# A change to a kernel

A Trainium2 kernel in raw Bass. Each change is traced through the code before it is run; then its result is given, and at the end why.

## The inputs

From the reference program:

~~~python
D_MODEL = 1024
BATCH = 1
SEQ = 512
DEPTH = 1
CHUNK = 64
Q_BLOCK = 128
EPS = 1e-6
H_A = 4
DH_A = 64
W_A = H_A * 2 * DH_A
H_B = 8
DH_B = 64
W_B = H_B * DH_B
H_I = 4
D_I = 64
TOPK_MAX = 256
N_MEM = 256
H_X = 4
DH_X = D_MODEL // H_X
N_GROUPS = 4
EXP_PER_GROUP = 8
N_EXPERTS = N_GROUPS * EXP_PER_GROUP
TOP_K_INNER = 2
D_EXPERT = 512
MOE_BLOCK = 256
IN_WIDTHS = (H_A * 2 * DH_A, H_A * 2 * DH_A, H_A * 2 * DH_A, H_B * DH_B, DH_B, DH_B, H_I * D_I, D_I, H_I)
D_IN = sum(IN_WIDTHS)
IN_SPLITS = tuple(sum(IN_WIDTHS[:i + 1]) for i in range(len(IN_WIDTHS) - 1))
kernel_name = "hybrid_diff_dsa_hiermoe_block"
_drawn_inputs = setup_inputs
def setup_inputs(seed: int = 0) -> dict:
    key = jax.random.key(seed)
    ks = jax.random.split(key, 32)
    def nrm(k, shape, scale):
        return jax.random.normal(k, shape, jnp.float32) * scale
    def gain(k, shape):
        return 1.0 + 0.02 * jax.random.normal(k, shape, jnp.float32)
    L, D = DEPTH, D_MODEL
    return {
        "x": nrm(ks[0], (BATCH, SEQ, D), 1.0),
        "mem": nrm(ks[1], (BATCH, N_MEM, D), 1.0),
        "mix_norm": gain(ks[2], (L, D)),
        "w_in": nrm(ks[3], (L, D, D_IN), D ** -0.5),
        "lam_q1": nrm(ks[4], (L, DH_A), 0.1),
        "lam_k1": nrm(ks[5], (L, DH_A), 0.1),
        "lam_q2": nrm(ks[6], (L, DH_A), 0.1),
        "lam_k2": nrm(ks[7], (L, DH_A), 0.1),
        "diff_subln": gain(ks[8], (L, 2 * DH_A)),
        "w_branch_a": nrm(ks[9], (L, W_A, D), W_A ** -0.5),
        "w_branch_b": nrm(ks[10], (L, W_B, D), W_B ** -0.5),
        "w_gate": nrm(ks[11], (L, D, 2 * D), D ** -0.5),
        "b_gate": nrm(ks[12], (L, 2 * D), 0.02),
        "w_out": nrm(ks[13], (L, D, D), D ** -0.5),
        "cross_norm": gain(ks[14], (L, D)),
        "mem_norm": gain(ks[15], (L, D)),
        "w_cq": nrm(ks[16], (L, D, D), D ** -0.5),
        "w_ckv": nrm(ks[17], (L, D, 2 * D), D ** -0.5),
        "w_co": nrm(ks[18], (L, D, D), D ** -0.5),
        "ffn_norm": gain(ks[19], (L, D)),
        "w_group": nrm(ks[20], (L, D, N_GROUPS), D ** -0.5),
        "b_group": nrm(ks[21], (L, N_GROUPS), 0.01),
        "w_router": nrm(ks[22], (L, D, N_EXPERTS), D ** -0.5),
        "b_router": nrm(ks[23], (L, N_EXPERTS), 0.01),
        "w1": nrm(ks[24], (L, N_EXPERTS, D, D_EXPERT), D ** -0.5),
        "w3": nrm(ks[25], (L, N_EXPERTS, D, D_EXPERT), D ** -0.5),
        "w2": nrm(ks[26], (L, N_EXPERTS, D_EXPERT, D), D_EXPERT ** -0.5),
        "final_norm": gain(ks[27], (D,)),
    }
def setup_inputs(seed=0):
    import zlib
    import numpy as np
    out = dict(_drawn_inputs(seed))
    spreads = {}
    factors = {'lam_q2': 2.759,
     'b_gate': 4.429,
     'cross_norm': 6.169,
     'mem_norm': 8.0,
     'b_group': 56.736,
     'b_router': 33.808,
     'final_norm': 9.706,
     'ffn_norm': 8.0}
    for name, (base, spread) in spreads.items():
        noise = np.random.default_rng([zlib.crc32(name.encode()), seed]).standard_normal(out[name].shape)
        drawn = base * np.exp(spread * noise) if base else spread * noise
        out[name] = __import__('jax').numpy.asarray(drawn.astype(out[name].dtype))
    for name, factor in factors.items():
        out[name] = (out[name] * factor).astype(out[name].dtype)
    return out
~~~

## The kernel

This version passes the check below. Parts that the changes do not touch are left out, as marked.

~~~python
import math
import concourse.bass as bass
from concourse import mybir
EPS = 1e-6
D = 1024
SEQ = 512
P = 128
KT = D // P
TT = SEQ // P
CHUNK = 64
H_A, DH_A = 4, 64
H_B, DH_B = 8, 64
# ... lines 13 to 19 left out
NE = NG * EPG
DE = 512
BLK = 64
TOPK = 2
MAX_OVER = SEQ * TOPK // (BLK + 1) + 1
N_BLOCKS = -(-(NE + MAX_OVER + 1) // 2) * 2
# ... lines 26 to 32 left out
def build(nc, x, mem, mix_norm, w_in, lam_q1, lam_k1, lam_q2, lam_k2, diff_subln, w_branch_a, w_branch_b,
          w_gate, b_gate, w_out, cross_norm, mem_norm, w_cq, w_ckv, w_co, ffn_norm, w_group, b_group,
          w_router, b_router, w1, w3, w2, final_norm, out):
    f32, f32r, bf16, i32 = mybir.dt.float32, mybir.dt.float32r, mybir.dt.bfloat16, mybir.dt.int32
    ACT, ALU, AX = mybir.ActivationFunctionType, mybir.AluOpType, mybir.AxisListType
    sbuf_at = [-(-nc.sbuf_base // 32) * 32]
    def region(nbytes):
        start = sbuf_at[0]
        sbuf_at[0] += -(-nbytes // 32) * 32
        return start
    def at(name, shape, dtype, start, offset=0):
        return nc.alloc_sbuf_tensor_at(name, shape, dtype, offset=start + offset)
    KB = 1024
    R_RAW = region(48 * KB)
    R_W = region(32 * KB)
    R_A = region(32 * KB)
# ... lines 49 to 54 stand in the diff
    wlo = [at(f"wlo{s}", [P, WCH], f32r, R_W, 16 * KB + 8 * KB * s) for s in range(2)]
    E_SLOTS = [R_RAW + 24 * KB, R_A, R_A + 8 * KB, R_RAW + 32 * KB, R_RAW + 40 * KB, R_RAW, R_RAW + 8 * KB,
               R_RAW + 16 * KB, R_W, R_W + 8 * KB, R_W + 16 * KB, R_B + 16 * KB, R_B + 24 * KB]
    H_SLOTS = [R_B, R_B + 8 * KB, R_W + 24 * KB, R_A + 16 * KB, R_A + 24 * KB]
    NS, NHS = len(E_SLOTS), len(H_SLOTS)
    eraw = [at(f"eraw{s}", [P, WCH], f32, a) for s, a in enumerate(E_SLOTS)]
    elo = [at(f"elo{s}", [P, WCH], f32r, a) for s, a in enumerate(E_SLOTS)]
    ehi = [at(f"ehi{s}", [P, WCH], f32r, a) for s, a in enumerate(H_SLOTS)]
# ... lines 63 to 96 left out
    gain_o = at("gain_o", [P, D], f32, R_C, 4 * KB)
# ... lines 98 to 114 left out
    Us = at("Us", [P, DE], f32, R_C, 34 * KB)
    Ys = at("Ys", [P, D], f32, R_C)
# ... lines 117 to 133 stand in the diff
            n *= s
        t = at(name, shape, dtype, R_S, small_at[0])
# ... lines 136 to 148 stand in the diff
    nw = small("nw", [P, 16])
    vv = small("vv", [P, 16])
    sqr = small("sqr", [P, 16])
    nmax = small("nmax", [P, 3, 4])
    ssum = small("ssum", [P, 3, 4])
    rsum = small("rsum", [P, 3, 4])
# ... lines 155 to 160 stand in the diff
    lamp = at("lamp", [P, 2, DH_A], f32, R_RAW, 36 * KB)
    rt_at = [0]
# ... lines 163 to 173 left out
    r_oh = [rview(TT, NE), rview(TT, NE)]
    r_gmax, r_m1, r_m2, r_least, r_gsum, r_e2, r_d2 = (rview(TT) for _ in range(7))
# ... lines 176 to 182 left out
    yslots = nc.dram_tensor("yslots", (N_BLOCKS * BLK, D), f32).ap()
    ps = [nc.alloc_psum_tensor(f"ps{b}", [P, 512], f32) for b in range(8)]
# ... lines 185 to 224 left out
    for n, (_, parts) in enumerate(chunks):
# ... lines 226 to 232 left out
    UNITS = A_UNITS + B_UNITS
# ... lines 234 to 280 left out
    for u in range(len(UNITS)):
# ... lines 282 to 284 left out
        if u + 3 < len(UNITS):
            _, qt, _ = UNITS[u + 3]
# ... lines 287 to 358 left out
    sem = nc.alloc_semaphore
# ... lines 360 to 362 left out
    e_loaded = [sem(f"e_loaded{s}") for s in range(NS)]
# ... lines 364 to 368 left out
    n_sum, n_mean, n_root, n_out = (sem(n) for n in ("norm_sum", "norm_mean", "norm_root", "norm_out"))
# ... lines 370 to 372 left out
    sig_done, mg_sum, mg_high, mg_low = sem("sig_done"), sem("mg_sum"), sem("mg_high"), sem("mg_low")
    cmax_done, cfin_done = sem("cmax_done"), sem("cfin_done")
    onehots, route_in, route_exp = sem("onehots"), sem("route_in"), sem("route_exp")
    slots_done = sem("slots_done")
    scattered = sem("scattered")
    dve_chain, act_chain, pool_chain = sem("dve_chain"), sem("act_chain"), sem("pool_chain")
    blk_loaded, xt_done, xs_hi, xs_lo = sem("blk_loaded"), sem("xt_done"), sem("xs_hi"), sem("xs_lo")
    e_whi, e_wlo, e_wused = sem("e_whi"), sem("e_wlo"), sem("e_wused")
    gs_done, us_done, gt_done, ut_done = sem("gs_done"), sem("us_done"), sem("gt_done"), sem("ut_done")
    gsum_done, sg_done, gg_done, usum_done = sem("gsum_done"), sem("sg_done"), sem("gg_done"), sem("usum_done")
    ht_done, hh_done, hl_done, pads_done = sem("ht_done"), sem("hh_done"), sem("hl_done"), sem("pads_done")
    ys_done = sem("ys_done")
# ... lines 385 to 390 stand in the diff
    for name, tiles in (("x", TT), ("ya", 1), ("mem", MT), ("h1", TT), ("h2", TT), ("out", TT)):
        NORM_NO[name] = len(NORMS) + 1 + (TT - 1 if name == "out" else 0)
        NORMS[name] = tiles
        OUT_UPTO[name] = sum(NORMS.values())
        SUM_UPTO[name] = sum(n for a, n in NORMS.items() if a != "ya")
# ... lines 396 to 418 left out
    SEQ_W = []
    for e in range(NE):
        SEQ_W += [(e, 0), (e, 1), (e, 2)] + ([(e - 1, 4)] if e else []) + [(e, 3)] + ([(e - 1, 5)] if e else [])
    SEQ_W += [(NE - 1, 4), (NE - 1, 5)]
    W_AT = {ec: n for n, ec in enumerate(SEQ_W)}
# ... lines 424 to 429 stand in the diff
    def expert_src(e, c):
        v = (w1v, w3v, w2v)[c // 2]
        if isinstance(e, int):
            return v[e, c % 2]
        return v[bass.ds(e, 1), c % 2].rearrange("e p k n -> (e p) k n")
# ... lines 435 to 438 left out
    def rows_of(slots, i):
        if isinstance(i, int):
            return slots[i * BLK:(i + 1) * BLK, :]
        return slots[bass.ds(i * BLK, BLK), :]
# ... lines 443 to 451 stand in the diff
        def _(sp):
            sp.dma_start(crows[0:8, :], mix_norm[0].rearrange("(k p) -> k p", p=P)).then_inc(in_loaded, 16)
            sp.dma_start(crows[8:16, :], cross_norm[0].rearrange("(k p) -> k p", p=P)).then_inc(in_loaded, 16)
            sp.dma_start(crows[16:24, :], mem_norm[0].rearrange("(k p) -> k p", p=P)).then_inc(in_loaded, 16)
            sp.dma_start(crows[24:40, :], b_gate[0].rearrange("(k p) -> k p", p=P)).then_inc(in_loaded, 16)
            sp.dma_start(crows[40:41, :], diff_subln).then_inc(in_loaded, 16)
            for i, v in enumerate((lam_q1, lam_k1, lam_q2, lam_k2)):
                sp.dma_start(lamr[:, i, :], v[0, :].partition_broadcast(P)).then_inc(in_loaded, 16)
            def load_chunk(n):
                if n >= RING:
                    sp.wait_ge(w_lo, n - RING + 1)
                ncol, parts = chunks[n]
                dst = raw[n % RING][:, 0:chunk_cols(n)].rearrange("p (k n) -> p k n", n=ncol)
                for src, k0, k1, c0, nc_ in parts:
# ... lines 466 to 472 stand in the diff
                    sp.wait_ge(bank_full[b], n + 1)
                    sp.dma_start(gain_f[:, :], ffn_norm[0, :].partition_broadcast(P)).then_inc(gain_loaded, 16)
                    sp.dma_start(gain_o[:, :], final_norm.partition_broadcast(P)).then_inc(gain_loaded, 16)
                    sp.dma_start(wr[:, :, 0:NG], w_group[0].rearrange("(k p) n -> p k n", p=P)).then_inc(gain_loaded, 16)
                    sp.dma_start(wr[:, :, NG:], w_router[0].rearrange("(k p) n -> p k n", p=P)).then_inc(gain_loaded, 16)
                    sp.dma_start(rt[:, 0:NG], b_group[0, :].partition_broadcast(P)).then_inc(gain_loaded, 16)
                    sp.dma_start(rt[:, NG:NG + NE], b_router[0, :].partition_broadcast(P)).then_inc(gain_loaded, 16)
# ... lines 480 to 487 left out
                elif s == ("norm", "h1"):
                    b, n = use["av", len(UNITS) - 1]
                    sp.wait_ge(bank_full[b], n + 1)
                    load_expert(0)
                elif s == ("cscore", H_X - 1):
                    b, n = use["fm", CH_CQ[-1], 1]
                    sp.wait_ge(bank_full[b], n + 1)
                    load_expert(1)
                    load_expert(2)
            for n in range(5, 5 + RING):
                sp.wait_ge(w_lo, [c for c in range(NCH) if c % RING == n - 5][-1] + 1)
                load_expert(n)
            b, n = use["tm", CH_CO[1], TT - 1]
            sp.wait_ge(bank_full[b], n + 1)
# ... lines 502 to 508 stand in the diff
            with sp.If(n_over > 0):
                with sp.Fori(NE, n_over + NE) as i:
                    e = sp.value_load(over_i[0:1, bass.ds(i - (NE - 1), 1)], min_val=0, max_val=NE - 1)
                    sp.wait_ge(e_wused, len(SEQ_W))
                    sp.wait_ge(over_pe, i * 4 - (NE * 4 - 1))
                    for c in range(6):
                        sp.dma_start(chunk_view(c, c), expert_src(e, c)).then_inc(over_loaded, 16)
                    sp.dma_start(blk[0:BLK, :], rows_of(xslots, i)).then_inc(over_loaded, 16)
            for t in range(TT):
                sp.wait_ge(n_out, OUT_UPTO["h2"] + t + 1)
                sp.dma_start(out[0, P * t:P * t + P, :], h[:, t, :]).then_inc(out_done, 16)
            sp.wait_ge(out_done, 16 * TT)
        @block.gpsimd
        def _(pool):
            links = [0]
            def link(ins):
                links[0] += 1
                ins.then_inc(pool_chain, 1)
                pool.wait_ge(pool_chain, links[0])
            link(pool.memset(ident[:, :], 0.0))
            link(pool.affine_select(out=ident[:, :], in_=ident[:, :], compare_op=ALU.not_equal, fill=1.0,
                                    base=0, pattern=[[-1, P]], channel_multiplier=1))
            link(pool.memset(zero[:, :], 0.0))
            pool.iota(dist[:, :], pattern=[[-1, SEQ]], base=SEQ - P, channel_multiplier=1,
                      allow_small_or_imprecise_dtypes=True).then_inc(const_done, 1)
            pool.wait_ge(raw_loaded[CH_G[2] % RING], raw_need[CH_G[2]])
            pool.dma_start(xslots.rearrange("(p a) (b n) -> p (a b) n", p=P, n=256),
                           zero[:, :].rearrange("p (o n) -> p o n", o=1).to_broadcast([P, N_BLOCKS * BLK * 4 // P, 256])
                           ).then_inc(zeroed, 16)
            pool.dma_start(yslots[NE * BLK:, :].rearrange("(p a) (b n) -> p (a b) n", p=P, n=256),
                           zero[:, :].rearrange("p (o n) -> p o n", o=1).to_broadcast([P, (N_BLOCKS - NE) * BLK * 4 // P, 256])
                           ).then_inc(zeroed, 16)
            b, n = use[("yT", "b", 3)]
            pool.wait_ge(bank_free[b], n + 1)
            pool.dma_start(h[:, :, :], x[0].rearrange("(t p) n -> p t n", p=P)).then_inc(h_loaded, 16)
            pool.wait_ge(mg_low, len(MERGES))
# ... lines 545 to 548 left out
            link(pool.affine_select(out=tri[:, :], in_=ones[:, :], compare_op=ALU.is_gt, fill=0.0,
                                    base=0, pattern=[[1, P]], channel_multiplier=-1))
            pool.iota(rt[:, 64:64 + NE], pattern=[[1, NE]], base=0, channel_multiplier=0,
                      allow_small_or_imprecise_dtypes=True).then_inc(const_done, 1)
            pool.wait_ge(zeroed, 32)
            for k in range(TOPK):
                pool.wait_ge(slots_done, k + 1)
                for t in range(TT):
                    pool.indirect_dma_start(
                        out=xslots, out_offset=bass.IndirectOffsetOnAxis(ap=slot_i[:, k, t:t + 1], axis=0),
                        in_=xf[:, t, :], in_offset=None).then_inc(scattered, 16)
            pool.wait_ge(scattered, 16 * TOPK * TT)
            pool.dma_start(blk[:, :], xslots[0:2 * BLK, :]).then_inc(blk_loaded, 16)
# ... lines 562 to 577 stand in the diff
                b, n = use[key]
                act.wait_ge(bank_full[b], n + 1)
                return ps[b]
# ... lines 581 to 585 left out
            def root(name, cols_):
                act.wait_ge(n_mean, NORM_NO[name])
                act.activation(sqr[:, 0:cols_], vv[:, 0:cols_], ACT.Sqrt).then_inc(n_root, 1)
            def root_of_tile(name, t):
                act.wait_ge(n_mean, NORM_NO[name] + t)
                act.activation(sqr[:, t:t + 1], vv[:, t:t + 1], ACT.Sqrt).then_inc(n_root, 1)
            def norm(name):
# ... lines 593 to 596 left out
                for t in range(NORMS[name]):
                    if first + t:
                        act.wait_ge(n_sum, first + t)
# ... lines 600 to 604 left out
                    act.activation((junk_c if name == "h2" else junk_raw)[:, :], src[:, t, :], ACT.Square,
                                   accum_out=ss[:, t:t + 1]).then_inc(n_sum, 1)
                    if name == "h2":
                        root_of_tile(name, t)
                if name != "h2":
                    root(name, NORMS[name])
# ... lines 611 to 617 stand in the diff
                kind = s[0]
                if kind == "cols":
                    p = tile_of(*s)
                    act.activation(cols[:, 0:40], p[:, 0:40], ACT.Copy)
                    act.activation(cols[:, 40:41], p[:, 40:41], ACT.Copy, scale=1.0 - LAMBDA_INIT).then_inc(freed(*s), 1)
# ... lines 623 to 650 left out
                elif kind == "fT":
                    _, t, half = s
# ... lines 653 to 711 left out
                elif kind == "exp":
                    u = s[1]
                    _, qt, _ = UNITS[u]
# ... lines 715 to 719 left out
                elif kind == "tr":
                    u = s[1]
                    br, qt, _ = UNITS[u]
# ... lines 723 to 785 left out
            def output(p):
                act.wait_ge(e_wused, W_AT[2 * p + 1, 5] + 1)
                if p:
                    act.wait_ge(y_stored, 16 * p)
                for n in (0, 1):
                    ins = act.activation(Ys[:, 512 * n:512 * n + 512], ps[4 + n][:, :], ACT.Copy)
                ins.then_inc(ys_done, 1)
                act.wait_ge(ys_done, p + 1)
                act.dma_start(yslots[2 * BLK * p:2 * BLK * (p + 1), :], Ys[:, :]).then_inc(y_stored, 16)
            def body(e):
# ... lines 796 to 805 left out
                if e:
                    act.wait_ge(gg_done, e)
# ... lines 808 to 810 left out
                act.wait_ge(e_wused, W_AT[e, 3] + 1)
                if e:
# ... lines 813 to 818 stand in the diff
                    act.wait_ge(ht_done, e + 1)
                    if e:
                        act.wait_ge(e_wused, W_AT[e - 2, 4] + 1)
                    act.activation(HTh[:, :, 0, :], Hraw[:, :, :], ACT.Copy).then_inc(hh_done, 1)
            rows_hi(0)
            for m in (0, 1):
                z = zero[:, 0:(2 + 2 * m) * BLK].rearrange("p (f n) -> p f n", n=BLK)
                act.activation(HTr[m][:, :, 1 - m, :], z, ACT.Copy).then_inc(pads_done, 1)
                if m == 0:
                    act.activation(HTh[:, :, 1, :], z, ACT.Copy)
                    act.activation(HTl[:, :, 1, :], z, ACT.Copy)
            act.wait_ge(scattered, 16 * TOPK * TT)
            for j in range(FIRST_SPLITS, NHS):
# ... lines 832 to 838 stand in the diff
                    act.wait_ge(over_pe, i * 4 - (NE * 4 - 2))
                    for half in (0, 1):
                        ins = act.activation(XTo[:, 4 * half:4 * half + 4, :],
                                             ps[7 * half][:, 0:4 * BLK].rearrange("p (k n) -> p k n", n=BLK), ACT.Copy)
                    ins.then_inc(over_act, 1)
                    act.wait_ge(over_pe, i * 4 - (NE * 4 - 3))
                    act.activation(Gs[0:BLK, :], ps[1][0:BLK, :], ACT.Copy)
                    act.activation(Us[0:BLK, :], ps[2][0:BLK, :], ACT.Copy).then_inc(over_act, 1)
                    act.wait_ge(over_pe, i * 4 - (NE * 4 - 4))
# ... lines 848 to 864 stand in the diff
            def link(ins):
                links[0] += 1
                ins.then_inc(dve_chain, 1)
                dve.wait_ge(dve_chain, links[0])
# ... lines 869 to 877 left out
            def inverse_root(name, n, c, step=0):
                v, r, w = vv[:, c], rs[:, c], nw[:, c]
                if name != "x" and step == 0:
                    dve.wait_ge(n_out, OUT_UPTO[name] - NORMS[name])
                dve.tensor_scalar(v, ss[:, c], 1.0 / n, EPS, ALU.mult, ALU.add).then_inc(n_mean, 1)
                dve.wait_ge(n_root, NORM_NO[name] + step)
                link(dve.reciprocal(r, sqr[:, c]))
                link(dve.tensor_tensor(w, r, r, ALU.mult))
                link(dve.tensor_tensor(w, w, v, ALU.mult))
                link(dve.tensor_scalar(w, w, -0.5, 1.5, ALU.mult, ALU.add))
                link(dve.tensor_tensor(r, r, w, ALU.mult))
            def norm(name):
                dve.wait_ge(n_sum, SUM_UPTO[name])
                inverse_root(name, D, slice(0, NORMS[name]))
                for t in range(NORMS[name]):
# ... lines 893 to 899 left out
                    ins.then_inc(n_out, 1)
            def norm_of_tile(name, t):
                dve.wait_ge(n_sum, SUM_UPTO[name] - TT + t + 1)
                inverse_root(name, D, slice(t, t + 1), t)
                dst, gain = (xf, gain_f) if name == "h2" else (h, gain_o)
                dve.scalar_tensor_tensor(dst[:, t, :], h[:, t, :], rs[:, t:t + 1], gain[:, :],
                                         ALU.mult, ALU.mult).then_inc(n_out, 1)
# ... lines 907 to 913 stand in the diff
                if kind == "norm" and s[1] != "h2":
                    norm(s[1])
                elif kind == "lambda":
                    dve.wait_ge(in_loaded, 16 * 9)
                    link(dve.tensor_tensor(lamp[:, :, :], lamr[:, 0:4:2, :], lamr[:, 1:4:2, :], ALU.mult))
                    dve.tensor_reduce(neglam[:, 2:4], lamp[:, :, :], AX.X, ALU.add).then_inc(lam_sum, 1)
# ... lines 920 to 931 left out
                elif kind in ("xT", "mT", "cT"):
                    k = s[1]
                    ncol = N_MEM if kind == "mT" else SEQ
                    lo, hi, g0 = {"xT": (xT_lo, xT_hi, 0), "mT": (mT_lo, mT_hi, 16), "cT": (cT_lo, cT_hi, 8)}[kind]
# ... lines 936 to 983 left out
                elif kind == "fin":
                    u = s[1]
                    br, qt, _ = UNITS[u]
# ... lines 987 to 1033 left out
                            norm_of_tile("h2", t - 1)
                    if what == "co1":
                        norm_of_tile("h2", TT - 1)
# ... lines 1037 to 1107 left out
            link(dve.tensor_tensor(r_tmp, r_tmp, r_first.unsqueeze(1).to_broadcast([P, TT, NE]), ALU.add))
            for k in range(TOPK):
                link(dve.tensor_tensor(r_oh[k], r_oh[k], r_tmp, ALU.mult))
# ... lines 1111 to 1116 stand in the diff
            link(dve.tensor_reduce(r_list[:, 1:], r_cmp, AX.X, ALU.add))
# ... lines 1118 to 1123 stand in the diff
            def rows_lo(p):
                dve.wait_ge(xs_hi, p + 1)
# ... lines 1126 to 1129 left out
                ins.then_inc(xs_lo, 1)
            def sum_halves(dst, bank, act_done, done, e):
                dve.wait_ge(act_done, e + 1)
                if e:
                    dve.wait_ge(gt_done if dst is Gs else ut_done, e)
                dve.tensor_tensor(dst[0:BLK, :], ps[bank][0:BLK, :], dst[BLK:P, :], ALU.add).then_inc(done, 1)
# ... lines 1136 to 1141 stand in the diff
                next_lo(e + 1, 2)
# ... lines 1143 to 1149 stand in the diff
                u = ps[6][:, 0:4 * BLK].rearrange("p (f n) -> p f n", n=BLK)
                if e >= 2:
                    dve.wait_ge(e_wused, W_AT[e - 2, 5] + 1)
                if e % 2 == 0:
# ... lines 1154 to 1156 left out
                    dve.tensor_tensor(HTr[0][:, :, 0, :], u[:, 2:4, :], gg[:, 2:4, :], ALU.mult).then_inc(ht_done, 1)
                else:
                    dve.tensor_tensor(HTr[1][:, :, 1, :], u, gg[:, :, :], ALU.mult).then_inc(ht_done, 1)
                next_lo(e + 1, 3)
                if e % 2 == 0:
# ... lines 1162 to 1173 stand in the diff
                    dve.wait_ge(over_act, i * 4 - (NE * 4 - 3))
                    dve.tensor_tensor(gg[:, :, :], ps[3][:, 0:4 * BLK].rearrange("p (f n) -> p f n", n=BLK),
                                      sg[:, :, :], ALU.mult).then_inc(over_dve, 1)
# ... lines 1177 to 1192 stand in the diff
                b, n = use[key]
                if n:
# ... lines 1195 to 1208 left out
            for s in steps:
# ... lines 1210 to 1214 left out
                elif kind == "fT":
                    _, t, half = s
                    pe.wait_ge(n_out, OUT_UPTO["h1"] + t + 1)
                    o = opened(*s)
                    for k in range(4):
                        kk = 4 * half + k
# ... lines 1221 to 1279 left out
                elif kind == "tm":
                    _, n, what, half = s
# ... lines 1282 to 1291 left out
                    for t in range(MT if what[:2] == "vc" else TT):
                        o = opened("tm", n, t) if half == 0 else ps[use[("tm", n, t)][0]]
                        a = slice(P * t, P * t + P)
                        for k in range(4):
                            kk = 4 * half + k
# ... lines 1297 to 1324 left out
                elif kind == "tr":
                    u = s[1]
                    br, qt, _ = UNITS[u]
# ... lines 1328 to 1347 left out
                elif kind == "merge":
                    _, n, j = s
# ... lines 1350 to 1426 left out
            def transpose_rows(p):
                pe.wait_ge(blk_loaded, 16 * (p + 1))
                if p:
                    pe.wait_ge(xs_lo, p)
                for k in range(KT):
                    ins = pe.transpose(ps[7 * (k // 4)][:, P * (k % 4):P * (k % 4) + P], blk[:, row_tile(k)], ident[:, :])
# ... lines 1433 to 1439 stand in the diff
                    v = slice(512 * k, 512 * k + 512)
                    pe.matmul(ps[1 + c // 2][:, :], a, hi[:, v], start=(kk == 0), stop=False)
                    ins = pe.matmul(ps[1 + c // 2][:, :], a, lo[:, v], start=False, stop=(kk == KT - 1))
                ins.then_inc(e_wused, 1)
# ... lines 1444 to 1449 left out
            def down_split(e):
                pe.wait_ge(e_wlo, SPLIT_AT[e, 4] + 1)
# ... lines 1452 to 1458 stand in the diff
                        ins = product(ps[4 + n][:, :], flat(HTh, f), flat(HTl, f), hi[:, v], lo[:, v], f == 0, False)
                ins.then_inc(e_wused, 1)
            def down_raw(e, c):
                n_ = W_AT[e, c]
                pe.wait_ge(*loaded(n_))
                pe.wait_ge(ht_done, e + 1)
# ... lines 1465 to 1471 stand in the diff
                if (e, c) in SPLIT_AT:
                    down_split(e)
                else:
                    down_raw(e, c)
            def body(e):
                if e % 2 == 0:
                    pe.wait_ge(xs_lo, e // 2 + 1)
# ... lines 1479 to 1482 left out
                if e:
                    pe.wait_ge(usum_done, e)
                up(e, 2)
                if e:
                    down(e - 1, 4)
                    pe.wait_ge(gg_done, e)
# ... lines 1489 to 1491 left out
                if e:
                    down(e - 1, 5)
# ... lines 1494 to 1499 stand in the diff
                if bank_uses[b]:
                    pe.wait_ge(bank_free[b], bank_uses[b])
# ... lines 1502 to 1504 left out
            down(NE - 1, 4)
            down(NE - 1, 5)
# ... lines 1507 to 1513 stand in the diff
                        ins = pe.matmul(ps[7 * (k // 4)][:, BLK * (k % 4):BLK * (k % 4) + BLK], blk[0:BLK, row_tile(k)],
                                        ident[0:BLK, 0:BLK], start=True, stop=True)
                    ins.then_inc(over_pe, 1)
                    pe.wait_ge(over_act, i * 4 - (NE * 4 - 1))
                    for c in range(4):
                        for k in range(4):
                            kk = 4 * (c % 2) + k
                            ins = pe.matmul(ps[1 + c // 2][0:BLK, :], XTo[:, kk, :], eraw[c][:, 512 * k:512 * k + 512],
                                            start=(kk == 0), stop=(kk == KT - 1))
                    ins.then_inc(over_pe, 1)
                    pe.wait_ge(over_act, i * 4 - (NE * 4 - 2))
                    for src, bank in ((Gs, 3), (Us, 6)):
# ... lines 1526 to 1528 left out
                    ins.then_inc(over_pe, 1)
                    pe.wait_ge(over_dve, i * 2 - (NE * 2 - 2))
                    for ff in range(4):
                        for n in (0, 1):
                            ins = pe.matmul(ps[4 + n][0:BLK, :], HTo[:, ff, :],
# ... lines 1534 to 1539 stand in the diff
def kernel(**inputs):
    import numpy as np
# ... lines 1542 to 1552 left out
~~~

## The check

Each version is built for the chip and then run in the instruction-level simulator with its race detector on. The run must end, and the outputs must be finite and agree with the reference within bounds. A version can fail by a data race, a semaphore race, a deadlock, NaN or inf, wrong values, a read of memory that it has not written, or a refusal by the build. The simulator fills memory that was never written with NaN and refuses most reads of bytes that still belong to an earlier tile.

## Change 1, to the kernel above

~~~diff
--- before.py
+++ after.py
@@ -49,6 +49,9 @@
     R_B = region(32 * KB)
     R_C = region(41 * KB)
     R_H = region(16 * KB)
+    R_S = region(8 * KB - 1200)
+    WORK1, DIST, ZERO = R_S, R_S + KB, R_S + 3 * KB
+    small_at = [4 * KB]
     WCH = 2048
     raw = [at(f"raw{s}", [P, WCH], f32, R_RAW, 8 * KB * s) for s in range(3)]
     whi = [at(f"whi{s}", [P, WCH], f32r, R_W, 8 * KB * s) for s in range(2)]
@@ -117,17 +120,21 @@
     HTr = [at("HTr0", [P, 2, 2, BLK], f32, R_C, 36 * KB), at("HTr1", [P, 4, 2, BLK], f32, R_C, 38 * KB)]
     HTh = at("HTh", [P, 2, 2, BLK], f32r, R_C, 37 * KB)
     HTl = at("HTl", [P, 2, 2, BLK], f32r, R_C, 23 * KB)
+    GT = at("GT", [P, SEQ], f32, DIST)
+    lane = at("lane", [P, P], f32, WORK1)
+    term = at("term", [P, P], f32, WORK1, 512)
+    slot_f = at("slot_f", [P, TOPK, TT], f32, R_C, 22 * KB + 512)
+    oh = [at("oh0", [P, 2, P], f32, R_C, 40 * KB), at("oh1", [P, 2, P], f32, ZERO)]
     XTo = at("XTo", [P, KT, BLK], f32, R_C, 24 * KB)
     HTo = at("HTo", [P, 4, BLK], f32, R_C, 8 * KB)
     gath = at("gath", [P, TOPK * TT, D], f32, R_B)
+    Yo = at("Yo", [BLK, D], f32, R_C, 28 * KB)
     sbuf = [[at(f"s{a}{m}", [P, SEQ], f32, R_RAW, (32, 36, 24)[a] * KB + 2 * KB * m) for m in (0, 1)]
             for a in range(3)]
     pT = [[at(f"pT{a}{m}", [P, TT, P], f32, R_RAW, (40, 28)[a] * KB + 2 * KB * m) for m in (0, 1)]
           for a in (0, 1)]
     cp = at("cp", [P, 2, TT, N_MEM], f32, R_RAW, 32 * KB)
     cpT = at("cpT", [P, MT, SEQ], f32, R_RAW, 40 * KB)
-    R_S = region(8 * KB - 1200)
-    small_at = [0]
     def small(name, shape, dtype=f32):
         n = 4
         for s in shape[1:]:
@@ -136,13 +143,13 @@
         small_at[0] += -(-n // 32) * 32
         assert small_at[0] <= 8 * KB - 1200, small_at
         return t
-    work = [None, small("work1", [P, 256]), at("work2", [P, 384], f32, R_RAW, 44 * KB),
+    work = [None, at("work1", [P, 256], f32, WORK1), at("work2", [P, 384], f32, R_RAW, 44 * KB),
             at("work3", [P, 512], f32, R_RAW, 46 * KB)]
-    dist = small("dist", [P, SEQ])
+    dist = at("dist", [P, SEQ], f32, DIST)
     ident = small("ident", [P, P])
     cols = small("cols", [P, 41])
     wi = small("wi", [P, TT, H_I])
-    zero = small("zero", [P, 256])
+    zero = at("zero", [P, 256], f32, ZERO)
     neglam = small("neglam", [P, 4])
     ss = small("ss", [P, 16])
     rs = small("rs", [P, 16])
@@ -155,6 +162,7 @@
     top8 = small("top8", [P, 8])
     g12 = small("g12", [P, TOPK, TT])
     slot_i = small("slot_i", [P, TOPK, TT], i32)
+    far_i = small("far_i", [P, TOPK, TT], i32)
     over_i = small("over_i", [P, 1 + MAX_OVER], i32)
     crows = at("crows", [41, P], f32, R_RAW, 32 * KB)
     lamr = at("lamr", [P, 4, DH_A], f32, R_RAW, 34 * KB)
@@ -385,6 +393,9 @@
     over_loaded, over_pe, over_act, over_dve = (sem(f"over_{n}") for n in ("loaded", "pe", "act", "dve"))
     all_stored = sem("all_stored")
     y_stored = sem("y_stored")
+    lane_done, gt_made, gt_turned, gt_kept = sem("lane_done"), sem("gt_made"), sem("gt_turned"), sem("gt_kept")
+    far_made, cleared, far_gathered, far_added = sem("far_made"), sem("cleared"), sem("far_gathered"), sem("far_added")
+    last_kept, last_made, tail_added = sem("last_kept"), sem("last_made"), sem("tail_added")
     gathered = [sem(f"gathered{b}") for b in range(TOPK * TT)]
     comb_done, out_done = sem("comb_done"), sem("out_done")
     NORMS, SUM_UPTO, OUT_UPTO, NORM_NO = {}, {}, {}, {}
@@ -424,6 +435,14 @@
     SPLITS = [(e, c) for e, c in SEQ_W if c < 4 or (c == 4 and e % 2 == 0)]
     SPLIT_AT = {ec: j for j, ec in enumerate(SPLITS)}
     NPAIR = NE // 2
+    LAST_SLOT = 2 * BLK * (NPAIR - 1)
+    END_W, END_S = NS * (len(SEQ_W) // NS - 1), NHS * 26
+    W_SLOT = [n % NS if n < END_W else (n - END_W) % (NS - 2) for n in range(len(SEQ_W))]
+    S_SLOT = [j % NHS if j < END_S else 2 + (j - END_S) % (NHS - 2) for j in range(len(SPLITS))]
+    def before(slots, n):
+        return max([m for m in range(n) if slots[m] == slots[n]], default=None)
+    LAST_IN_RB = max([n for n, s in enumerate(W_SLOT) if s >= NS - 2]
+                     + [W_AT[SPLITS[j]] for j, s in enumerate(S_SLOT) if s < 2])
     w1v = w1[0].rearrange("e (c p k) n -> e c p k n", c=2, k=4)
     w3v = w3[0].rearrange("e (c p k) n -> e c p k n", c=2, k=4)
     w2v = w2[0].rearrange("e (c p k) n -> e c p k n", c=2, k=2)
@@ -443,9 +462,10 @@
     def chunk_view(slot, c):
         return eraw[slot][:, :].rearrange("p (k n) -> p k n", n=512 if c < 4 else D)
     def loaded(n):
-        return e_loaded[n % NS], 16 * (n // NS + 1)
+        return e_loaded[W_SLOT[n]], 16 * W_SLOT[:n + 1].count(W_SLOT[n])
     def last_use(j):
-        return W_AT[SPLITS[j - NHS]] + 1
+        return W_AT[SPLITS[before(S_SLOT, j)]] + 1
+    LAST_BANKS = [(0, 7), (1, 2), (3, 6), (4, 5)]
     block = nc.Block()
     with block:
         @block.sync
@@ -466,7 +486,7 @@
                     sp.dma_start(dst[:, k0:k1, c0:c0 + nc_], src).then_inc(raw_loaded[n % RING], 16)
             def load_expert(n):
                 e, c = SEQ_W[n]
-                sp.dma_start(chunk_view(n % NS, c), expert_src(e, c)).then_inc(e_loaded[n % NS], 16)
+                sp.dma_start(chunk_view(W_SLOT[n], c), expert_src(e, c)).then_inc(e_loaded[W_SLOT[n]], 16)
             for s in steps:
                 if s == ("norm", "h2"):
                     b, n = use[LAST_CAV]
@@ -502,7 +522,7 @@
             for n in range(5 + RING, NS):
                 load_expert(n)
             for n in range(NS, len(SEQ_W)):
-                sp.wait_ge(e_wused, n - NS + 1)
+                sp.wait_ge(e_wused, before(W_SLOT, n) + 1)
                 load_expert(n)
             sp.wait_ge(slots_done, TOPK + 1)
             n_over = sp.value_load(over_i[0:1, 0:1], min_val=0, max_val=MAX_OVER)
@@ -562,16 +582,31 @@
             for p in range(1, NPAIR):
                 pool.wait_ge(xt_done, p)
                 pool.dma_start(blk[:, :], xslots[2 * BLK * p:2 * BLK * (p + 1), :]).then_inc(blk_loaded, 16)
+                if p == 1:
+                    pool.wait_ge(gg_done, 2)
+                    pool.iota(lane[:, :], pattern=[[1, P]], base=LAST_SLOT, channel_multiplier=0,
+                              allow_small_or_imprecise_dtypes=True).then_inc(lane_done, 1)
+            def gather(index, last, signal):
+                for t in range(TT):
+                    for k in range(TOPK):
+                        j = TOPK * t + k
+                        pool.indirect_dma_start(
+                            out=gath[:, j, :], out_offset=None, in_=yslots,
+                            in_offset=bass.IndirectOffsetOnAxis(ap=index[:, k, t:t + 1], axis=0),
+                            bounds_check=last, oob_is_err=False).then_inc(signal[j], 16)
+            pool.wait_ge(e_wused, LAST_IN_RB + 1)
+            pool.memset(gath[:, :, :], 0.0).then_inc(cleared, 1)
+            pool.wait_ge(cleared, 1)
+            pool.wait_ge(y_stored, 16 * (NPAIR - 1))
+            gather(slot_i, LAST_SLOT - 1, gathered)
             n_over = pool.value_load(over_i[0:1, 0:1], min_val=0, max_val=MAX_OVER)
-            pool.wait_ge(y_stored, n_over * 16 + 16 * NPAIR)
-            pool.sem_inc(all_stored, 1)
-            pool.wait_ge(all_stored, 1)
-            for t in range(TT):
-                for k in range(TOPK):
-                    j = TOPK * t + k
-                    pool.indirect_dma_start(
-                        out=gath[:, j, :], out_offset=None, in_=yslots,
-                        in_offset=bass.IndirectOffsetOnAxis(ap=slot_i[:, k, t:t + 1], axis=0)).then_inc(gathered[j], 16)
+            with pool.If(n_over > 0):
+                pool.wait_ge(comb_done, TOPK * TT)
+                pool.memset(gath[:, :, :], 0.0).then_inc(cleared, 1)
+                pool.wait_ge(cleared, 2)
+                pool.wait_ge(far_made, 1)
+                pool.wait_ge(y_stored, n_over * 16 + 16 * (NPAIR - 1))
+                gather(far_i, N_BLOCKS * BLK - 1, [far_gathered] * (TOPK * TT))
         @block.scalar
         def _(act):
             def tile_of(*key):
@@ -611,7 +646,7 @@
             def split_hi(j):
                 n = W_AT[SPLITS[j]]
                 act.wait_ge(*loaded(n))
-                act.activation(ehi[j % NHS][:, :], eraw[n % NS][:, :], ACT.Copy).then_inc(e_whi, 1)
+                act.activation(ehi[S_SLOT[j]][:, :], eraw[W_SLOT[n]][:, :], ACT.Copy).then_inc(e_whi, 1)
             for t in range(TT):
                 act.dma_start(xrow[:, t, :], x[0, P * t:P * t + P, :]).then_inc(x_loaded[t], 16)
             for s in steps:
@@ -813,6 +848,9 @@
                     act.wait_ge(usum_done, e)
                 act.activation(Us[BLK:P, :], ps[2][BLK:P, :], ACT.Copy).then_inc(us_done, 1)
                 next_hi(e + 1, 3)
+                if e == NE - 2:
+                    act.wait_ge(gt_turned, 1)
+                    act.activation(GT[:, :], ps[7][:, :], ACT.Copy).then_inc(gt_kept, 1)
                 if e % 2 == 0:
                     if e:
                         output(e // 2 - 1)
@@ -832,7 +870,9 @@
                 split_hi(j)
             for e in range(NE):
                 body(e)
-            output(NPAIR - 1)
+            act.wait_ge(e_wused, len(SEQ_W))
+            act.wait_ge(y_stored, 16 * (NPAIR - 1))
+            act.activation(Ys[:, 0:512], ps[4][:, :], ACT.Copy).then_inc(last_kept, 1)
             n_over = act.value_load(over_i[0:1, 0:1], min_val=0, max_val=MAX_OVER)
             with act.If(n_over > 0):
                 with act.Fori(NE, n_over + NE) as i:
@@ -848,17 +888,20 @@
                     act.activation(sg[:, :, :], ps[3][:, 0:4 * BLK].rearrange("p (f n) -> p f n", n=BLK),
                                    ACT.Sigmoid).then_inc(over_act, 1)
                     act.wait_ge(over_pe, i * 4 - (NE * 4 - 5))
-                    act.wait_ge(y_stored, i * 16 - 16 * (NE - NPAIR))
+                    act.wait_ge(y_stored, i * 16 - 16 * (NE - NPAIR + 1))
                     for n in (0, 1):
-                        ins = act.activation(Ys[0:BLK, 512 * n:512 * n + 512], ps[4 + n][0:BLK, :], ACT.Copy)
+                        ins = act.activation(Yo[:, 512 * n:512 * n + 512], ps[4 + n][0:BLK, :], ACT.Copy)
                     ins.then_inc(over_act, 1)
                     act.wait_ge(over_act, i * 4 - (NE * 4 - 4))
-                    act.dma_start(rows_of(yslots, i), Ys[0:BLK, :]).then_inc(y_stored, 16)
+                    act.dma_start(rows_of(yslots, i), Yo[:, :]).then_inc(y_stored, 16)
             for t in range(TT):
-                act.wait_ge(comb_done, TOPK * (t + 1))
+                act.wait_ge(tail_added, 2 * t + 2)
                 act.wait_ge(n_sum, SUM_UPTO["h2"] + t)
                 act.activation(junk_c[:, :], h[:, t, :], ACT.Square, accum_out=ss[:, t:t + 1]).then_inc(n_sum, 1)
-                root_of_tile("out", t)
+                if t % 2 == 1:
+                    step = t // 2
+                    act.wait_ge(n_mean, NORM_NO["out"] + step)
+                    act.activation(sqr[:, t - 1:t + 1], vv[:, t - 1:t + 1], ACT.Sqrt).then_inc(n_root, 1)
         @block.vector
         def _(dve):
             links = [0]
@@ -907,7 +950,7 @@
             def split_lo(j):
                 n = W_AT[SPLITS[j]]
                 dve.wait_ge(e_whi, j + 1)
-                dve.tensor_tensor(elo[n % NS][:, :], eraw[n % NS][:, :], ehi[j % NHS][:, :].bitcast(f32),
+                dve.tensor_tensor(elo[W_SLOT[n]][:, :], eraw[W_SLOT[n]][:, :], ehi[S_SLOT[j]][:, :].bitcast(f32),
                                   ALU.subtract).then_inc(e_wlo, 1)
             for s in steps:
                 kind = s[0]
@@ -1111,6 +1154,7 @@
                 link(dve.tensor_reduce(r_least, r_oh[k], AX.X, ALU.add))
                 dve.tensor_copy(slot_i[:, k, :], r_least).then_inc(slots_done, 1)
                 dve.wait_ge(slots_done, k + 1)
+                link(dve.tensor_copy(slot_f[:, k, :], r_least))
             wide = [P, MAX_OVER, NE]
             link(dve.tensor_tensor(r_cmp, r_end.unsqueeze(1).to_broadcast(wide),
                                    r_iota[:, 0:MAX_OVER].unsqueeze(2).to_broadcast(wide), ALU.is_le))
@@ -1118,6 +1162,10 @@
             link(dve.tensor_scalar(r_list[:, 1:], r_list[:, 1:], float(NE - 1), None, ALU.min))
             link(dve.tensor_copy(r_list[:, 0:1], r_end[:, NE - 1:NE]))
             dve.tensor_copy(over_i[:, :], r_list).then_inc(slots_done, 1)
+            far = r_oh[0][:, 0:2, 0:TT]
+            link(dve.tensor_scalar(far, slot_f[:, :, :], float(NE * BLK), float(4 * N_BLOCKS * BLK), ALU.is_lt, ALU.mult))
+            link(dve.tensor_tensor(far, far, slot_f[:, :, :], ALU.add))
+            dve.tensor_copy(far_i[:, :, :], far).then_inc(far_made, 1)
             def next_lo(e, c):
                 if (e, c) in SPLIT_AT and SPLIT_AT[e, c] >= NHS:
                     split_lo(SPLIT_AT[e, c])
@@ -1136,6 +1184,10 @@
             def body(e):
                 next_lo(e + 1, 0)
                 sum_halves(Gs, 1, gs_done, gsum_done, e)
+                if e == NE - 4:
+                    last_gates()
+                if e == NE - 1:
+                    combine(2)
                 next_lo(e + 1, 1)
                 if e % 2 == 1 and e // 2 + 1 < NPAIR:
                     rows_lo(e // 2 + 1)
@@ -1143,7 +1195,11 @@
                 dve.wait_ge(sg_done, e + 1)
                 dve.tensor_tensor(gg[:, :, :], ps[3][:, 0:4 * BLK].rearrange("p (f n) -> p f n", n=BLK),
                                   sg[:, :, :], ALU.mult).then_inc(gg_done, 1)
+                if e == NE - 1:
+                    combine(2)
                 sum_halves(Us, 2, us_done, usum_done, e)
+                if e == NE - 1:
+                    combine(2)
                 next_lo(e, 4)
                 dve.wait_ge(ut_done, e + 1)
                 dve.wait_ge(gg_done, e + 1)
@@ -1162,12 +1218,36 @@
                     dve.wait_ge(hh_done, e // 2 + 1)
                     dve.tensor_tensor(HTl[:, :, 0, :], Hraw[:, :, :], HTh[:, :, 0, :].bitcast(f32),
                                       ALU.subtract).then_inc(hl_done, 1)
+            combined = [0]
+            def combine(n):
+                for _ in range(n):
+                    j = combined[0]
+                    t, k = j // TOPK, j % TOPK
+                    dve.wait_ge(gathered[j], 16)
+                    if j:
+                        dve.wait_ge(comb_done, j)
+                    dve.scalar_tensor_tensor(h[:, t, :], gath[:, j, :], g12[:, k, t:t + 1], h[:, t, :],
+                                             ALU.mult, ALU.add).then_inc(comb_done, 1)
+                    combined[0] += 1
+            def last_gates():
+                dve.wait_ge(lane_done, 1)
+                for t in range(TT):
+                    o = oh[t // 2][:, t % 2, :]
+                    link(dve.tensor_scalar(o, lane[:, :], slot_f[:, 0, t:t + 1], g12[:, 0, t:t + 1], ALU.is_equal, ALU.mult))
+                    link(dve.tensor_scalar(term[:, :], lane[:, :], slot_f[:, 1, t:t + 1], g12[:, 1, t:t + 1],
+                                           ALU.is_equal, ALU.mult))
+                    dve.tensor_tensor(o, o, term[:, :], ALU.add).then_inc(gt_made, 1)
             rows_lo(0)
             for j in range(FIRST_SPLITS, NHS):
                 split_lo(j)
             dve.wait_ge(pads_done, 2)
             for e in range(NE):
                 body(e)
+            combine(2)
+            dve.wait_ge(comb_done, TOPK * TT)
+            dve.wait_ge(e_wused, len(SEQ_W))
+            dve.wait_ge(y_stored, 16 * (NPAIR - 1))
+            dve.tensor_copy(Ys[:, 512:1024], ps[5][:, :]).then_inc(last_kept, 1)
             n_over = dve.value_load(over_i[0:1, 0:1], min_val=0, max_val=MAX_OVER)
             with dve.If(n_over > 0):
                 with dve.Fori(NE, n_over + NE) as i:
@@ -1177,16 +1257,32 @@
                     dve.wait_ge(over_dve, i * 2 - (NE * 2 - 1))
                     dve.tensor_tensor(HTo[:, :, :], ps[6][:, 0:4 * BLK].rearrange("p (f n) -> p f n", n=BLK),
                                       gg[:, :, :], ALU.mult).then_inc(over_dve, 1)
+                dve.wait_ge(far_gathered, 16 * TOPK * TT)
+                for t in range(TT):
+                    for k in range(TOPK):
+                        j = TOPK * t + k
+                        if j:
+                            dve.wait_ge(far_added, j)
+                        dve.scalar_tensor_tensor(h[:, t, :], gath[:, j, :], g12[:, k, t:t + 1], h[:, t, :],
+                                                 ALU.mult, ALU.add).then_inc(far_added, 1)
+                dve.wait_ge(far_added, TOPK * TT)
+            def add_last(t):
+                for n in (0, 1):
+                    dve.wait_ge(last_made, 2 * t + n + 1)
+                    v = h[:, t, 512 * n:512 * n + 512]
+                    dve.tensor_tensor(v, ps[LAST_BANKS[t][n]][:, :], v, ALU.add).then_inc(tail_added, 1)
+            def scale_out(t):
+                dve.scalar_tensor_tensor(h[:, t, :], h[:, t, :], rs[:, t:t + 1], gain_o[:, :],
+                                         ALU.mult, ALU.mult).then_inc(n_out, 1)
+            def out_roots(step):
+                dve.wait_ge(n_sum, SUM_UPTO["h2"] + 2 * step + 2)
+                inverse_root("out", D, slice(2 * step, 2 * step + 2), step)
             for t in range(TT):
-                for k in range(TOPK):
-                    j = TOPK * t + k
-                    dve.wait_ge(gathered[j], 16)
-                    dve.scalar_tensor_tensor(h[:, t, :], gath[:, j, :], g12[:, k, t:t + 1], h[:, t, :],
-                                             ALU.mult, ALU.add).then_inc(comb_done, 1)
-                    dve.wait_ge(comb_done, j + 1)
-                if t:
-                    norm_of_tile("out", t - 1)
-            norm_of_tile("out", TT - 1)
+                add_last(t)
+            for step in (0, 1):
+                out_roots(step)
+                scale_out(2 * step)
+                scale_out(2 * step + 1)
         @block.tensor
         def _(pe):
             def opened(*key):
@@ -1433,7 +1529,7 @@
                 ins.then_inc(xt_done, 1)
             def up(e, c):
                 pe.wait_ge(e_wlo, SPLIT_AT[e, c] + 1)
-                hi, lo = ehi[SPLIT_AT[e, c] % NHS], elo[W_AT[e, c] % NS]
+                hi, lo = ehi[S_SLOT[SPLIT_AT[e, c]]], elo[W_SLOT[W_AT[e, c]]]
                 for k in range(4):
                     kk = 4 * (c % 2) + k
                     a = Xs[e // 2 % 2][:, kk, e % 2, :, :].rearrange("p a n -> p (a n)")
@@ -1452,7 +1548,7 @@
                 pe.wait_ge(hl_done, e // 2 + 1)
                 if e:
                     pe.wait_ge(ys_done, e // 2)
-                hi, lo = ehi[SPLIT_AT[e, 4] % NHS], elo[W_AT[e, 4] % NS]
+                hi, lo = ehi[S_SLOT[SPLIT_AT[e, 4]]], elo[W_SLOT[W_AT[e, 4]]]
                 for f in (0, 1):
                     for n in (0, 1):
                         v = slice(D * f + 512 * n, D * f + 512 * n + 512)
@@ -1465,7 +1561,7 @@
                 for f in (0, 1):
                     for n in (0, 1):
                         ins = pe.matmul(ps[4 + n][:, :], flat(HTr[e % 2], f + (2 * (c - 4) if e % 2 else 0)),
-                                        eraw[n_ % NS][:, D * f + 512 * n:D * f + 512 * n + 512],
+                                        eraw[W_SLOT[n_]][:, D * f + 512 * n:D * f + 512 * n + 512],
                                         start=False, stop=(e % 2 == 1 and c == 5 and f == 1))
                 ins.then_inc(e_wused, 1)
             def down(e, c):
@@ -1494,6 +1590,12 @@
                     pe.wait_ge(ht_done, e)
                 if e % 2 == 0 and e // 2 + 1 < NPAIR:
                     transpose_rows(e // 2 + 1)
+                if e == NE - 2:
+                    pe.wait_ge(gt_made, TT)
+                    pe.wait_ge(xs_lo, NPAIR)
+                    for t in range(TT):
+                        ins = pe.transpose(ps[7][:, P * t:P * t + P], oh[t // 2][:, t % 2, :], ident[:, :])
+                    ins.then_inc(gt_turned, 1)
                 pe.wait_ge(usum_done, e + 1)
                 turn(Us, 6).then_inc(ut_done, 1)
             for b in range(8):
@@ -1507,7 +1609,7 @@
             n_over = pe.value_load(over_i[0:1, 0:1], min_val=0, max_val=MAX_OVER)
             with pe.If(n_over > 0):
                 pe.sem_inc(over_pe, 1)
-                pe.wait_ge(ys_done, NPAIR)
+                pe.wait_ge(last_kept, 2)
                 with pe.Fori(NE, n_over + NE) as i:
                     pe.wait_ge(over_loaded, i * 112 - (NE * 112 - 112))
                     for k in range(KT):
@@ -1534,6 +1636,14 @@
                                             eraw[4 + ff // 2][:, D * (ff % 2) + 512 * n:D * (ff % 2) + 512 * n + 512],
                                             start=(ff == 0), stop=(ff == 3))
                     ins.then_inc(over_pe, 1)
+            pe.wait_ge(last_kept, 2)
+            pe.wait_ge(gt_kept, 1)
+            pe.wait_ge(usum_done, NE)
+            pe.wait_ge(ht_done, NE)
+            for t in range(TT):
+                for n in (0, 1):
+                    pe.matmul(ps[LAST_BANKS[t][n]][:, :], GT[:, P * t:P * t + P], Ys[:, 512 * n:512 * n + 512],
+                              start=True, stop=True).then_inc(last_made, 1)
 _INS = ["x", "mem", "mix_norm", "w_in", "lam_q1", "lam_k1", "lam_q2", "lam_k2", "diff_subln", "w_branch_a",
         "w_branch_b", "w_gate", "b_gate", "w_out", "cross_norm", "mem_norm", "w_cq", "w_ckv", "w_co", "ffn_norm",
         "w_group", "b_group", "w_router", "b_router", "w1", "w3", "w2", "final_norm"]
~~~

### Trace

1. The diff, in its order.
 - Layout: R_S moves up. WORK1 is bytes 0-1023, DIST 1024-3071, ZERO 3072-4095, and small_at starts at 4096. New tensors are GT, lane, term, slot_f, oh0/oh1, Yo and far_i.
 - Semaphores: lane_done, gt_*, far_*, cleared, last_*, tail_added.
 - Slot tables: W_SLOT, S_SLOT, before, LAST_IN_RB; `loaded` and `last_use` are rewritten.
 - SP: load_expert and its ring wait use W_SLOT.
 - Pool: iota into lane, memset of gath, bounded gathers, a far gather under If.
 - ACT: split_hi slots; GT copied out of bank 7; the last Ys half; Yo for overflow blocks; root steps in pairs.
 - DVE: split_lo slots, slot_f, far_i, last_gates, combine, the tail.
 - PE: slot names, transposes of oh into bank 7, final matmuls into LAST_BANKS.

2. Layout. GT is 512 floats, 2 KiB, exactly DIST. lane and term are 512 bytes each inside WORK1. oh1 is 1 KiB, exactly ZERO. oh0 is R_C 40-41 KiB, the end of that region, after HTr1 at 38-40. ZERO is last read by the pads; `dve.wait_ge(pads_done, 2)` precedes every DVE body, and oh1 is written at e == 28. Whether slot_f (R_C + 22.5 KiB) or Yo (R_C 28-32 KiB) meets a neighbour depends on omitted lines.

3. Weight slots. NE = 32, so len(SEQ_W) = 192; NS = 13 and NHS = 5. END_W = 13*(14-1) = 169. For n < 169 the slot is n % 13, then (n-169) % 11. n = 168 has slot 12, n = 169 slot 0, n = 180 slot 0, n = 191 slot 0. `before(W_SLOT, 169)` is 156, so SP waits for 157, the old count; n = 180 waits for 170. `loaded` counts occurrences per slot, so the levels match the increments. This closes.

4. Does gath overwrite live weights? R_B holds E slots 11 and 12 and H slots 0 and 1. The last W with slot >= 11 is 168. S_SLOT uses j % 5 up to j = 129; j = 126 is the last with slot < 2. Splits come nine to a pair of experts (four in the even body's order, five in the odd), so 126 = 14*9 is (28, 0), with W_AT = 4 + 27*6 = 166. LAST_IN_RB = 168 and Pool waits for 169 uses, after every PE read of R_B. This closes.

5. The H ring at the end. From j = 130 the slots are 2 + (j-130) % 3. Listing:
 - 127 (28,1) slot 2; 128 (28,2) slot 3; 129 (28,3) slot 4.
 - 130 (29,0) slot 2; 131 (29,1) slot 3; 132 (29,2) slot 4; 133 (28,4) slot 2; 134 (29,3) slot 3.
 The ring is now three deep. `last_use(j)` returns `W_AT[SPLITS[before(S_SLOT, j)]] + 1`. For j = 130, 131, 132 that names (28,1), (28,2), (28,3), all in PE's body 28. For j = 133, before is 130, which is (29,0): W_AT = 4 + 28*6 = 172, so the level is 173. The five-deep ring named j - 5 = 128, (28,2), an earlier use.

6. Where does ACT issue split 133? DVE's `split_lo` waits `e_whi >= j + 1`, so ACT must issue splits in j order: (29,2), then (28,4), then (29,3). ACT's body prints, unbroken: `act.wait_ge(e_wused, W_AT[e, 3] + 1)`, `if e:`, `act.wait_ge(usum_done, e)`, the Us copy with `us_done`, then `next_hi(e + 1, 3)`. For e = 28 that last call is j = 134. No (e,4) call stands between the Us copy and it, nor between the e_wused wait and the copy. So (28,4) must sit earlier in body 28, in the omitted lines above. The call itself is not printed, but its place before the us_done increment follows from the count.

7. Can PE give 173 uses while ACT stands there? PE's body 28 makes (28,0), (28,1), (28,2), (27,4), (28,3), (27,5): W 166 to 171, so e_wused reaches 172. Its last lines are `pe.wait_ge(usum_done, e + 1)` and `turn(Us, 6)`; (29,0) is in body 29, after them on the same in-order stream. usum_done 29 comes from DVE's `sum_halves(Us, 2, us_done, usum_done, e)`, which waits `us_done >= 29`. us_done 29 is the Us copy in ACT's body 28, behind the wait for 173. The cycle is ACT on PE's (29,0), PE on DVE's usum 29, DVE on ACT's us_done 29.

8. Can anything loosen it? e_wused is incremented only by PE's `up`, `down_split` and `down_raw`. Pulling LDWEIGHTS ahead does not run a later matmul, since the Trainium skill's page on TensorE states that MATMULs stay in program order. The omitted definition of next_hi is the natural caller of `last_use`; without that wait, ehi slot 2 would be overwritten with (28,4) while (29,0) is still to be read. The old distance of five made the wait harmless, and distance three reaches across the expert boundary. At e = 30, j = 142 likewise names j = 139, (31,0).

9. Does the printed j = 134 also stick? It names 131, (29,1), level 174. It stands after the us_done increment, so PE could run on to (29,0) and (29,1), whose lo parts DVE has made. That one closes; only (e,4) crosses.

10. The remaining places. Slots from 1920 up exceed `bounds_check` 1919 and keep the memset zero. far_i adds 12800 for slots below 2048, beyond 3199, so the If path takes only overflow blocks. Lane values 1920-2047 are exact in fp32. DVE's combine at e = 31 needs gathers after y_stored 240, which is fifteen outputs issued by ACT: output(14) is in body 30 and needs W_AT[29, 5], in PE's body 30, so no cycle there. Final matmuls wait last_kept 2 and gt_kept 1, so Ys and GT are written, and every bank of LAST_BANKS is covered by usum_done, ht_done, last_kept or gt_kept. Roots run in two steps of two columns, and NORM_NO gives n_mean and n_root enough increments for both.

11. Weighing. The layout, the gathers and the tail hold where their lines are printed. The fault met first is the hi-split of (28,4), which waits for a PE use that itself waits on the Us copy ACT has not issued. It does not depend on timing. The remaining doubt is that the exact call line is omitted. The forecast is a hang in expert 28's body.

Verdict before the run: it deadlocks (chance of passing: 14 in 100).

### Result

The version deadlocked.

~~~text
DeadlockException: Deadlock detected!
simulate(): machine quiescent with 13 timeline(s) still parked — deadlock:
  Core 0: DVE waits for ACT, ACT waits for PE, PE waits for DVE.
  The program has branches, so an instruction said to be still to come may never run.
  Core 0: DVE is stuck at I-4832 (EventSemaphore, just before kernel.py:1183): us_done (Sem179) is 28 and must be >= 29. ACT I-2608 (Activation, kernel.py:849) would add 1, but comes 3 instructions after I-2604, where ACT is stuck; 3 more instructions would add to it.
  Core 0: ACT is stuck at I-2604 (EventSemaphore, just before kernel.py:649): e_wused (Sem177) is 172 and must be >= 173. PE I-10205 (Matmult, kernel.py:1538) would add 1, but comes 12 instructions after I-10192, where PE is stuck; 19 more instructions would add to it.
  Core 0: PE is stuck at I-10192 (Matmult, kernel.py:1542): usum_done (Sem185) is 28 and must be >= 29. DVE I-4833 (TensorTensor, kernel.py:1183) would add 1, but comes 1 instruction after I-4832, where DVE is stuck; 3 more instructions would add to it.
  Core 0: SP is stuck at I-660 (DMACopy, kernel.py:489): e_wused (Sem177) is 172 and must be >= 173. PE I-10205 (Matmult, kernel.py:1538) would add 1, 
~~~

## Trying a fix

Steps 5 to 7 found it: ACT's split 133 wants `e_wused` 173, PE stops at 172 awaiting `usum_done` 29, and DVE awaits `us_done` 29. Four high parts are live, so the tail needs four slots outside `R_B`. PE's final matmuls also need the last overflow copies finished.

~~~diff
--- before.py
+++ after.py
@@ -63,5 +63,5 @@
     eraw = [at(f"eraw{s}", [P, WCH], f32, a) for s, a in enumerate(E_SLOTS)]
     elo = [at(f"elo{s}", [P, WCH], f32r, a) for s, a in enumerate(E_SLOTS)]
-    ehi = [at(f"ehi{s}", [P, WCH], f32r, a) for s, a in enumerate(H_SLOTS)]
+    ehi = [at(f"ehi{s}", [P, WCH], f32r, a) for s, a in enumerate(H_SLOTS + [E_SLOTS[NS - 3]])]
     xT_hi = at("xT_hi", [P, KT, SEQ], f32r, R_A)
     xT_lo = at("xT_lo", [P, KT, SEQ], f32r, R_A, 16 * KB)
@@ -438,6 +438,7 @@
     LAST_SLOT = 2 * BLK * (NPAIR - 1)
     END_W, END_S = NS * (len(SEQ_W) // NS - 1), NHS * 26
-    W_SLOT = [n % NS if n < END_W else (n - END_W) % (NS - 2) for n in range(len(SEQ_W))]
-    S_SLOT = [j % NHS if j < END_S else 2 + (j - END_S) % (NHS - 2) for j in range(len(SPLITS))]
+    W_SLOT = [n % NS if n < END_W else (n - END_W) % (NS - 3) for n in range(len(SEQ_W))]
+    S_SLOT = [j % NHS if j < END_S else 2 + (j - END_S) % (NHS - 1) for j in range(len(SPLITS))]
+    LAST_IN_LENT = max(n for n, s in enumerate(W_SLOT) if s == NS - 3)
     def before(slots, n):
         return max([m for m in range(n) if slots[m] == slots[n]], default=None)
@@ -465,5 +466,6 @@
         return e_loaded[W_SLOT[n]], 16 * W_SLOT[:n + 1].count(W_SLOT[n])
     def last_use(j):
-        return W_AT[SPLITS[before(S_SLOT, j)]] + 1
+        prev = before(S_SLOT, j)
+        return (LAST_IN_LENT if prev is None else W_AT[SPLITS[prev]]) + 1
     LAST_BANKS = [(0, 7), (1, 2), (3, 6), (4, 5)]
     block = nc.Block()
@@ -1637,4 +1639,5 @@
                                             start=(ff == 0), stop=(ff == 3))
                     ins.then_inc(over_pe, 1)
+                pe.wait_ge(over_act, n_over * 4)
             pe.wait_ge(last_kept, 2)
             pe.wait_ge(gt_kept, 1)
~~~

Weight slot 10 is last used by load 166, so split 133 waits for 167, below 172. Split 142 waits for 183, which PE reaches in body 30 without the Us copy; 134 and 143 stand after it. The ten-slot weight ring asks for 178 at load 187. The added `over_act` wait keeps final matmuls off banks 4 and 5 during an overflow copy. Left-out placements, such as `junk_c` against `Ys`, may hide another race. Chance of passing: 66 in 100.

The patched version passed the check.

The run confirms that the wait cycle is gone; the patched version was not run on a chip. The patch cures the fault and keeps the change's early release of `R_B`. It gives up one weight slot: the last loads rotate through ten instead of eleven. No run tested the added `over_act` wait alone, so the pass does not prove the overflow hazard, and the result does not show that the branch was taken.

## Why change 1 failed

In-order streams whose semaphore waits form a cycle cannot proceed; the rule comes from the code and the message. Before the change, `W_AT[SPLITS[j - NHS]] + 1` gave split 133 level 169, from split 128, (28,2), which PE reaches within body 28. A chip would hang too: the Trainium skill's page on debugging hangs names unsatisfiable semaphore waits as a cause.

The trace in hindsight. Steps 5 to 7 decided it. Steps 6 and 8 inferred the (28,4) call and the caller of `last_use` from left-out lines; the result bears out both.

Step 10 is false where it says "every bank of LAST_BANKS is covered by usum_done, ht_done, last_kept or gt_kept". On the overflow path ACT still copies `ps[4 + n][0:BLK, :]` into Yo on the last trip, and none of those four waits follows that read before PE's final matmuls into banks 4 and 5. The failing run stopped before it. ACT adds four to over_act on each trip, the last after the Yo copy, so the patched version's `pe.wait_ge(over_act, n_over * 4)` orders PE after it.

To carry over. When a change shortens a buffer ring, recompute for every trip after the change which earlier use each refill waits for, and check that the engine making that use can reach it before the waiting engine's own later increments are needed.
